# A change to a kernel

A Trainium2 kernel in Tile. Each change is traced through the code before it is run; then its result is given, and at the end why.

## The inputs

From the reference program:

~~~python
D_MODEL = 1024
BATCH = 1
SEQ = 256
DEPTH = 2
GRID_W = 64
CTX_LEN = 256
N_MIXERS = 3
N_MOD = 9
FFN_HIDDEN = 256 * ((8 * D_MODEL + 767) // 768)
FFN_RESIDUAL = 0.5
DN_HEAD_DIM = 128
DN_HEADS = D_MODEL // DN_HEAD_DIM
DN_CONV = 5
DN_CHUNK = 64
SWA_HEAD_DIM = 64
SWA_HEADS = D_MODEL // SWA_HEAD_DIM
SWA_KV_HEADS = SWA_HEADS // 4
WINDOW = 128
ATTN_BLOCK = 128
RET_HEADS = 4
RET_QK_DIM = D_MODEL // RET_HEADS
RET_V_DIM = 2 * RET_QK_DIM
RET_CHUNK = 128
ROPE_BASE = 10000.0
EPS = 1e-6
D_RNN = 1024
RNN_BLOCKS = 16
RNN_BLOCK = D_RNN // RNN_BLOCKS
CONV_WIDTH = 4
LRU_C = 8.0
N_HEADS = 16
QK_NOPE = 64
QK_ROPE = 32
V_HEAD = 64
Q_LORA = 384
KV_LORA = 256
ROPE_THETA = 10000.0
Q_BLOCK = 128
D_MIX = N_HEADS * V_HEAD
IN_WIDTH = 2 * D_RNN + Q_LORA + KV_LORA + QK_ROPE + 2 * D_MIX
D_FF = 3 * D_MODEL
FFN_CONV_WIDTH = 3
ALPHA = (2 * DEPTH) ** 0.25
BETA = (8 * DEPTH) ** -0.25
NEG_INF = -1e30
_drawn_inputs = setup_inputs
def setup_inputs(seed=0):
    out = dict(first_inputs(seed))
    for name, value in second_inputs(seed + 1).items():
        if name != "x":
            out[name + "_2"] = value
    return out
def setup_inputs(seed=0):
    import zlib
    import numpy as np
    out = dict(_drawn_inputs(seed))
    spreads = {}
    factors = {'norm_g': 6.241,
     'dn_o_gain': 8.0,
     'swa_q_gain': 8.0,
     'swa_k_gain': 8.0,
     'swa_sink': 8.0,
     'conv_b_2': 4.044,
     'gx_b_2': 8.0,
     'ga_b_2': 8.0,
     'q_norm_g_2': 8.0,
     'kv_norm_g_2': 8.0,
     'ffn_conv_b_2': 6.07}
    for name, (base, spread) in spreads.items():
        noise = np.random.default_rng([zlib.crc32(name.encode()), seed]).standard_normal(out[name].shape)
        drawn = base * np.exp(spread * noise) if base else spread * noise
        out[name] = __import__('jax').numpy.asarray(drawn.astype(out[name].dtype))
    for name, factor in factors.items():
        out[name] = (out[name] * factor).astype(out[name].dtype)
    return out
~~~

## The kernel

This version passes the check below. Parts that the changes do not touch are left out, as marked.

~~~python
import math
from contextlib import ExitStack
import concourse.bass as bass
import concourse.tile as tile
from concourse import mybir
from concourse._compat import with_exitstack
F32 = mybir.dt.float32
F32R = mybir.dt.float32r
BF16 = mybir.dt.bfloat16
I32 = mybir.dt.int32
AF = mybir.ActivationFunctionType
ALU = mybir.AluOpType
AX = mybir.AxisListType
P = 128
# ... lines 15 to 17 left out
NJ = 22
DN_H = 8
def f(ap):
    return ap.bitcast(F32)
def const_table():
# ... lines 23 to 25 left out
    c = {}
    c["ident"] = (j == t)
    c["ones"] = np.ones((P, P))
    c["tri_f"] = (j <= t)
    c["tri_b"] = (j >= t)
# ... lines 31 to 41 stand in the diff
        if w < 32:
            r[b * 64 + w + 32, o] = -1.0
        else:
            r[b * 64 + w - 32, o] = 1.0
    c["rot64"] = r
# ... lines 47 to 58 left out
    cols = (tok % 64).astype(np.float32)
    ang = np.concatenate([rows[:, None] * inv[None, :], cols[:, None] * inv[None, :]], axis=1)
# ... lines 61 to 64 left out
    cols_, off, parts = {}, 0, []
    for k, v in c.items():
        v = np.asarray(v, dtype=np.float32)
        cols_[k] = (off, v.shape[1])
        off += v.shape[1]
        parts.append(v)
    return cols_, np.ascontiguousarray(np.concatenate(parts, axis=1))
def bf_table():
# ... lines 73 to 76 left out
    parts = [
# ... lines 78 to 81 left out
    return np.ascontiguousarray(np.concatenate([np.asarray(p, np.float32) for p in parts], axis=1)).astype(ml_dtypes.bfloat16)
CONST_COLS = const_table()[0]
# ... lines 84 to 87 left out
PAR_SPEC = [
    ("norm_g", 48), ("ada_b", 144), ("dn_conv", 120), ("dn_o_gain", 1), ("swa_q_gain", 1), ("swa_k_gain", 1),
    ("conv_w_2", 64), ("conv_b_2", 16), ("gx_b_2", 16), ("ga_b_2", 16), ("lru_lambda_2", 16),
    ("q_norm_g_2", 6), ("kv_norm_g_2", 4), ("ln1_g_2", 16), ("ln1_b_2", 16), ("ffn_conv_w_2", 288),
    ("ffn_conv_b_2", 96), ("ln2_g_2", 16), ("ln2_b_2", 16), ("cond", 16),
# ... lines 93 to 103 left out
def layouts(a):
# ... lines 105 to 112 left out
    par = {n: vec(np.asarray(a[n])) for n, _ in PAR_SPEC if n in a and n not in ("swa_q_gain", "swa_k_gain")}
    par.update(swa_q_gain=gq, swa_k_gain=gk, cond=cond)
    o["par"] = np.ascontiguousarray(np.concatenate([par[n] for n, _ in PAR_SPEC], axis=1))
    row = np.concatenate([a["dn_dt_bias"].reshape(-1), a["dn_a_log"].reshape(-1), a["swa_sink"].reshape(-1)])
# ... lines 117 to 160 left out
def weave(items, extra):
    out, at = [], 0
    for n, it in enumerate(items):
# ... lines 164 to 166 left out
        at = upto
# ... lines 168 to 177 left out
    for part, e in zip(DN_ORDER, extra):
# ... lines 179 to 205 left out
class Ker:
    def __init__(self, ctx, tc, I, out):
        self.tc, self.I, self.out = tc, I, out
# ... lines 209 to 220 left out
        self.threads, self.done = [], set()
        self.order, self.at, self.loaded = pieces(), 0, 0
        self.fed, self.solving = set(), 0
        self.dm, self.cv, self.ahead = [], [], NRAW - 2
    def note(self, eng, op, a, k):
# ... lines 226 to 231 left out
        cols = sum(1 for x in ins if math.prod(x.shape[1:]) == 1)
# ... lines 233 to 270 left out
    def need(self, *aps, b=0, p=0, s=0, when=None, e=None):
        return aps, b, p, s, when, e
    def free_of(self, kind):
        return self.pools[kind][1] - len(self.live[kind])
    def spawn(self, gen, prio):
        self.threads.append([prio, self.n, gen, self.need()])
        self.n += 1
        self.threads.sort(key=lambda t: t[:2])
    def run(self):
        while self.threads:
            best = None
            for th in self.threads:
                aps, b, p, s, when, e = th[3]
# ... lines 284 to 301 left out
    def get(self, kind, shape, dt=F32):
# ... lines 303 to 307 left out
    def free(self, *tiles):
        for t in tiles:
            for s in self.live.values():
                if t.tensor.name in s:
                    s.remove(t.tensor.name)
                    break
            else:
                raise AssertionError(t.tensor.name)
    def bank(self):
        return self.get("p", (P, 512))
    def blk(self, dt=F32, shape=(P, 512)):
        return self.get("b", shape, dt)
    def small(self, n=64):
        return self.get("s", (P, 64))[:, :n]
    def par(self, name, i=None, n=1):
        o, w = PAR_COLS[name]
        if i is None:
            return self.par_t[:, o:o + w]
        return self.par_t[:, o + i:o + i + n]
    def cload(self, t, names):
        cols = [CONST_COLS[n] for n in names]
        lo, hi = cols[0][0], cols[-1][0] + cols[-1][1]
        self.nc.sync.dma_start(t[:, :hi - lo], self.I["const"][:, lo:hi])
        return [t[:, o - lo:o - lo + w] for o, w in cols]
    def flex(self, n):
        now = self.clock["tensor"]
        d = max(now, self.clock["vector"]) + 65 + 1.04 * n
        g = max(now, self.clock["gpsimd"]) + 60 + 2.28 * n + (BIAS if self.solving else 0)
        return self.nc.vector if d <= g else self.nc.gpsimd
    def source(self, key):
        I, n = self.I, key[0]
        if n in ("ada", "w1"):
            return I[n][key[1], key[2], key[3]] if n == "w1" else I[n][key[1], key[2], key[3]], 1024
        if n == "w2":
            lo, hi = 1024 * key[4], min(1024 * key[4] + 1024, NJ * P)
# ... lines 343 to 357 left out
    def fill(self):
        while self.loaded < len(self.order) and self.free_of("r") and len(self.dm) < self.ahead:
# ... lines 360 to 363 left out
            if len(src.shape) == 3:
                dst = dst.rearrange("p (t c) -> p t c", t=src.shape[1])
            self.nc.sync.dma_start(dst, src)
            self.dm.append((key, t, n))
            self.loaded += 1
    def convert(self):
        while self.free_of("w"):
            e = next((e for e in self.dm if e[0][0] != "ada"), None)
            if e is None:
# ... lines 373 to 376 left out
            h, lo = w[:, 0], w[:, 1]
            self.nc.scalar.copy(h[:, :n], t[:, :n])
            self.flex(n).tensor_tensor(lo[:, :n], t[:, :n], f(h[:, :n]), ALU.subtract)
            self.free(t)
            self.cv.append((key, h, lo))
            self.fill()
    def modulation(self, until=None):
        while self.order[self.at][0] == "ada" and until not in self.fed:
            self.fill()
            k, t, _ = self.dm.pop(0)
            assert k == self.order[self.at], (k, self.order[self.at])
            self.at += 1
            yield self.need(t, p=1)
            self.ada(k[1], k[2], k[3], t)
    def pull(self, *key):
        yield from self.modulation()
        assert self.order[self.at] == key, (self.order[self.at], key)
        self.at += 1
        self.fill()
        self.convert()
        k, h, lo = self.cv.pop(0)
        assert k == key
        self.fill()
        yield self.need(lo)
        return h, lo
    def mm3(self, ps, wh, wl, xh, xl, start, stop):
        nc = self.nc
        nc.tensor.matmul(ps, wh, xh, start=start, stop=False)
        nc.tensor.matmul(ps, wh, xl, start=False, stop=False)
        nc.tensor.matmul(ps, wl, xh, start=False, stop=stop)
    def linear(self, ps, W, nk, X, first=0, total=None, off=0, done=True):
# ... lines 408 to 413 stand in the diff
        if done:
            self.free(W[0])
    def linear2(self, n, keys, X):
        W, B = [], []
        for key in keys:
            w = yield from self.pull(*key)
            W.append(w)
        yield self.need(p=2)
        B = [self.bank() for _ in keys]
        for k in range(8):
            xh, xl = X[k]
            w = slice(k * P, k * P + P)
            yield self.need(xl)
            for (wh, wl), ps in zip(W, B):
# ... lines 428 to 430 left out
        return B
    def tile_out(self, n, key, X):
        W = yield from self.pull(*key)
        yield self.need(p=1)
        ps = self.bank()
        yield from self.linear(ps[:, :n], W, len(X), X)
        return ps
    def split(self, y, h, lo):
        self.nc.scalar.copy(h, y)
# ... lines 440 to 445 stand in the diff
            return t[:, 0], t[:, 1]
        return self.blk(F32R), self.blk(F32R)
    def free_pairs(self, X):
        for h, l in X:
# ... lines 450 to 452 left out
    def setup(self):
        nc, I = self.nc, self.I
        keep = lambda n, shape, dt=F32: self.keep.tile(list(shape), dt, name=n)
# ... lines 456 to 460 left out
        nc.sync.dma_start(c0, I["par"][:, o:o + w])
        nc.vector.memset(self.cond, 0.0)
        nc.scalar.activation(self.cond[:, :, 0:2], c0.rearrange("p (k r) -> p k r", r=2), AF.Silu)
        for k in range(8):
            nc.sync.dma_start(self.x[k], I["xt"][:, k])
        self.ident, self.ones = self.cload(keep("io", (P, 256)), ["ident", "ones"])
        nc.sync.dma_start(self.par_t, I["par"])
# ... lines 468 to 470 left out
        self.row = keep("row", (P, 48))
        nc.sync.dma_start(self.row, I["row"])
        self.half = keep("half", (P, 8))
        nc.vector.memset(self.half, 0.5)
# ... lines 475 to 479 left out
        nc.vector.tensor_scalar(self.cw, self.par("dn_conv"), 0.5, None, ALU.mult)
        self.hgain = keep("hgain", (P, 1))
        nc.vector.tensor_scalar(self.hgain, self.par("dn_o_gain"), 0.5, None, ALU.mult)
        self.gq = keep("gq", (P, 1))
        nc.vector.tensor_scalar(self.gq, self.par("swa_q_gain"), 0.125, None, ALU.mult)
# ... lines 485 to 491 left out
    def c4(self, t):
        return t.rearrange("p (c n) -> p c n", n=P)
# ... lines 494 to 497 left out
        ps = self.aps
# ... lines 499 to 506 left out
    def ada_end(self, i, slot, ps):
        nc = self.nc
        yield self.need(b=1)
# ... lines 510 to 512 left out
        yield self.need(t, p=1)
        pt = self.bank()
# ... lines 515 to 531 left out
    def has(self, *keys):
        return lambda: all(k in self.done for k in keys)
    def stat(self, k, lo, hi):
# ... lines 535 to 539 left out
        elif k == 7:
            self.last = sq
        else:
            self.flex(n).tensor_tensor(self.acc[:, :n], self.acc[:, :n], sq[:, :n], ALU.add)
            self.free(sq)
    def norm(self, i, sub, segs):
        nc = self.nc
        lo, hi = segs[0][0], segs[-1][1]
        n = hi - lo
        nch = n // P
        yield self.need(self.acc, p=1)
        st = self.bank()
        for m, t in enumerate((self.acc, self.last)):
# ... lines 553 to 557 left out
        self.free(self.acc, self.last)
# ... lines 559 to 563 left out
        nc.vector.tensor_tensor(dg[:, :n].rearrange("p (c t) -> p c t", t=P),
                                self.ident.unsqueeze(1).to_broadcast([P, nch, P]),
                                r[:, 0:nch].unsqueeze(2).to_broadcast([P, nch, P]), ALU.mult)
        self.free(r)
        yield from self.modulation((i, 3 * sub + 1))
        yield self.need(dg, p=1, when=self.has(("ada", i, 3 * sub), ("ada", i, 3 * sub + 1)))
        bc = self.bank()
        nc.tensor.matmul(bc[:, :n], self.ones, dg[:, :n])
        self.free(dg)
        T, X = [], []
        for k in range(10):
            if k < 8:
                t = self.blk()
                nc.vector.tensor_tensor(t[:, :n], self.x[k][:, lo:hi], bc[:, :n], ALU.mult)
                for a, b, w in segs:
                    nc.scalar.activation(t[:, a - lo:b - lo], t[:, a - lo:b - lo], AF.Identity,
                                         scale=self.gs[i][sub][:, k, w:w + 1], bias=self.mod[i][3 * sub][:, k, w:w + 1])
                T.append((t, self.pair(n)))
                nc.scalar.copy(T[k][1][0], t[:, :n])
            if k >= 2:
                t, (h, l) = T[k - 2]
                self.flex(n).tensor_tensor(l, t[:, :n], f(h), ALU.subtract)
                self.free(t)
                X.append((h, l))
        self.free(bc)
        return X
    def residual(self, k, ps, i, slot, segs, nxt):
        lo = segs[0][0]
        for a, b, w in segs:
            self.nc.vector.scalar_tensor_tensor(self.x[k][:, a:b], ps[:, a - lo:b - lo],
                                                self.mod[i][slot][:, k, w:w + 1], self.x[k][:, a:b], ALU.mult, ALU.add)
        if nxt:
            self.stat(k, *nxt)
# ... lines 597 to 603 stand in the diff
            else:
                pp = []
# ... lines 606 to 619 stand in the diff
            for m in range(3):
                W = yield from self.pull("w2", i, which, k, m)
                if m == 0:
                    yield self.need(p=1)
                    ps = self.bank()
                yield from self.linear(ps[:, :n], W, min(8, NJ - 8 * m), G, 8 * m, NJ)
            yield self.need(when=self.has(("ada", i, slot)))
            self.residual(k, ps[:, :n], i, slot, segs, nxt)
            self.free(ps)
        self.free_pairs(G)
    def gates(self, ps):
        nc = self.nc
        abt = self.blk()
        nc.scalar.copy(abt[:32], ps[:32])
        self.free(ps)
        yield self.need(abt, p=1)
        pt = self.bank()
        for c in range(4):
            nc.tensor.transpose(pt[:, 32 * c:32 * c + 32], abt[:32, c * P:(c + 1) * P], self.ident[:32, :32])
        self.free(abt)
        ab = pt[:, :128].rearrange("p (c n) -> p c n", n=32)
        bc = lambda o: self.row[:, o:o + 8].unsqueeze(1).to_broadcast([P, 4, 8])
        pre, u, l, den, z2, na = (self.small() for _ in range(6))
        v4 = lambda t, d: t[:, 32 * d:32 * d + 32].rearrange("p (c h) -> p c h", h=8)
        self.G = {n: self.small() for n in ("beta", "g", "gcc", "e1", "e2", "al")}
        beta, g, gcc, e1, e2, al = (self.G[n] for n in ("beta", "g", "gcc", "e1", "e2", "al"))
        for d in range(2):
            nc.vector.tensor_tensor(v4(pre, d), ab[:, :, 16 * d:16 * d + 8], bc(8 * d), ALU.add)
            nc.scalar.activation(v4(beta, d), ab[:, :, 16 * d + 8:16 * d + 16], AF.Exp, scale=-1.0)
        self.free(pt)
# ... lines 650 to 653 left out
        for d in range(2):
            nc.vector.scalar_tensor_tensor(v4(g, d), v4(l, d), -1.0,
                                           na[:, 8 * d:8 * d + 8].unsqueeze(1).to_broadcast([P, 4, 8]), ALU.mult, ALU.mult)
        self.free(pre, u, l, den, z2, na)
        yield self.need(g, p=1)
# ... lines 659 to 669 left out
        self.done.add("gates")
    def softplus(self, pre, u, l, den, z2):
        nc = self.nc
        nc.vector.scalar_tensor_tensor(u, pre, -1.0, pre, ALU.mult, ALU.max)
        nc.scalar.activation(u, u, AF.Exp, scale=-1.0)
# ... lines 675 to 688 left out
    def dn_tile(self, t, ps, s, name):
        nc = self.nc
        yield self.need(ps, b=2, e="scalar")
        acc = self.blk()
        pv = ps.rearrange("p (s t) -> p s t", s=2)
        av = acc.rearrange("p (s t) -> p s t", s=2)
        tap = lambda d: self.cw[:, 24 * d + t:24 * d + t + 1]
        nc.scalar.activation(acc, ps, AF.Copy, scale=tap(2))
# ... lines 697 to 702 left out
        yield self.need(acc, b=1, e="scalar")
        th = self.blk()
        nc.scalar.activation(th, acc, AF.Tanh)
        yield self.need(th, e="vector")
# ... lines 707 to 709 left out
    def dn_first(self, h, s):
        nc = self.nc
        yield self.need(s=2, when=lambda: "kf" in s)
# ... lines 713 to 725 left out
        yield self.need(k, p=1)
        kt = turned(k)
        yield self.need(kt, b=2, e="scalar")
        squares(kt, ssk)
        yield self.need(kt, b=1, e="scalar")
# ... lines 731 to 733 left out
        yield self.need(k, p=1)
# ... lines 735 to 737 left out
        yield self.need(ssk, s=2, e="vector", when=self.has("gates"))
# ... lines 739 to 747 left out
        yield self.need(b=1)
        dg = s["dg"] = self.blk(F32, (P, 8, 32))
        DM = []
        for d in range(2):
# ... lines 752 to 757 left out
            nt = s["nt", d] = self.blk()
# ... lines 759 to 762 left out
            mask = self.bf("ge" if d == 0 else "le").unsqueeze(1).to_broadcast([P, 4, P])
            nc.vector.tensor_tensor(self.c4(dm), self.c4(gb), mask, ALU.add)
            yield self.need(dm, b=1, e="scalar")
            for c in range(4):
                nc.scalar.activation(self.ch(dm, c), self.ch(dm, c), AF.Exp, bias=self.gcol("gcc", d, c, h))
# ... lines 768 to 770 left out
            yield self.need(dm, nt)
            self.flex(512).tensor_tensor(nt, nt, dm, ALU.mult)
            yield self.need(nt, e="vector" if d == 0 else "scalar")
            for b in range(4):
                r = slice(32 * b, 32 * b + 32)
                src = self.c4(nt)[r, :, r]
# ... lines 777 to 779 left out
                else:
                    nc.scalar.copy(dst, src)
            DM.append(dm)
        self.free(kk)
        self.spawn(self.dn_solve(h, s), 1)
        yield self.need(when=lambda: "qf" in s)
        q = s["qf"]
        yield self.need(q, p=2)
# ... lines 788 to 792 left out
        yield self.need(qt, b=1, e="scalar")
# ... lines 794 to 800 left out
        for d in range(2):
            yield self.need(s["qg", d])
            self.flex(512).tensor_tensor(s["qg", d], q, s["qg", d], ALU.mult)
        self.free(q)
        yield self.need(when=lambda: "vf" in s)
        v = s["vf"]
        yield self.need(v, p=1)
        vt = turned(v)
        self.free(v)
        yield self.need(vt, nk, b=1, e="vector")
        s["v"] = self.blk()
        nc.vector.tensor_tensor(self.c4(s["v"]), self.c4(vt), nk.unsqueeze(2).to_broadcast([P, 4, P]), ALU.mult)
        self.free(vt, nk)
        self.done.add(("first", h))
    def dn_solve(self, h, s):
        nc = self.nc
        dg = s["dg"]
        yield self.need(dg, b=1, when=lambda: self.free_of("r") > 0)
# ... lines 819 to 821 left out
        tr = self.blk()
        t = tr[:32, :256]
        d1 = self.dr.tile([8, P, 32], F32, tag="d1", name=self.nm("d1"))
        nc.sync.dma_start(d1.rearrange("s p i -> p s i"), dg)
# ... lines 826 to 902 stand in the diff
        yield self.need(when=self.has(("first", h)))
        ps = yield from prod(tt, s["v"])
        yield self.need(ps, b=1, e="vector")
        u = s["u", d] = self.blk()
        nc.vector.tensor_tensor(c4(u), c4(ps), cc[:, 4 * d:4 * d + 4].unsqueeze(2).to_broadcast([P, 4, P]), ALU.mult)
        self.free(ps)
        yield self.need(b=1)
# ... lines 910 to 919 stand in the diff
        cc = s["c"]
        yield self.need(when=self.has(("inv", h, 0), ("inv", h, 1)))
        self.free(s["k"], s["v"])
        yield self.need(b=2, p=3, s=1)
# ... lines 924 to 967 left out
        on = V[0]
        nc.vector.tensor_tensor(self.c4(on), self.c4(o), rs.unsqueeze(2).to_broadcast([P, 4, P]), ALU.mult)
        self.free(o, V[1])
        yield self.need(on, p=1)
        ps = self.bank()
        for c in range(4):
            nc.tensor.transpose(self.ch(ps, c), self.ch(on, c), self.ident)
        nc.scalar.activation(on, ps, AF.Copy, scale=self.hgain)
        self.free(ps, s["c"], s["ss"], sso)
        self.OT[h] = on
        self.done.add(("ot", h))
        yield self.need(when=self.has(("z", h)))
        self.flex(512).tensor_tensor(on, on, self.Z[h], ALU.mult)
        self.free(self.Z[h])
        yield self.need(on, b=2, when=self.has("dnx"))
        self.Y[h] = self.pair(512)
        self.split(on, *self.Y[h])
        self.free(on)
        self.done.add(("y", h))
    def deltanet(self, X, i, segs, nxt):
        nc = self.nc
        away = self.dr.tile([P, 8, 512], F32, tag="away", name=self.nm("away"))
# ... lines 990 to 1004 stand in the diff
        self.spawn(self.gates(ps), 0)
        def heads(h):
            yield self.need(b=ROOM, s=2, when=self.has(("mz", h - FLIGHT)) if h >= FLIGHT else None)
            s = {"h": h}
            for name, t in (("kf", 8 + h), ("qf", h), ("vf", 16 + h)):
                ps = yield from self.tile_out(512, ("dn_in", 0, t), X)
                self.spawn(self.dn_tile(t, ps, s, name), 5)
                if name == "kf":
                    self.spawn(self.dn_first(h, s), 3)
        def silu(h, ps):
            yield self.need(ps, b=1, e="scalar")
            z = self.Z[h] = self.blk()
            nc.scalar.activation(z, ps, AF.Tanh, scale=0.5)
# ... lines 1018 to 1020 left out
            self.done.add(("z", h))
        def gate(h):
            yield self.need(b=6)
            ps = yield from self.tile_out(512, ("dn_in", 0, 24 + h), X)
            self.spawn(silu(h, ps), 5)
        for what, h in sum(DN_ORDER, []):
            yield from (heads(h) if what == "h" else gate(h))
        yield self.need()
        self.free_pairs(X)
        self.done.add("dnx")
        yield self.need(b=8 + 16)
        self.x = [self.blk() for _ in range(8)]
        for k in range(8):
            nc.sync.dma_start(self.x[k], away[:, k])
        for k in range(8):
            yield self.need(when=self.has(*[("y", h) for h in range(8)]))
            ps = yield from self.tile_out(512, ("dn_out", 0, k), self.Y)
# ... lines 1038 to 1044 stand in the diff
        cos, sin = self.cload(cs, ["swa_cos", "swa_sin"])
        rot, = self.cload(rb[:, :P], ["rot64"])
        bd64, = self.cload(rb[:, P:], ["bd64"])
        kpad = [[self.blk() for s in range(2)] for g in range(4)]
        for g in range(4):
# ... lines 1050 to 1063 left out
        def rope(y, out):
# ... lines 1065 to 1068 left out
            t, t2 = t[:, :256], t[:, 256:]
            self.flex(256).tensor_tensor(t, y, cos, ALU.mult)
            nc.vector.tensor_tensor(t2, ps[:, :256], sin, ALU.mult)
            self.free(ps)
            self.flex(256).tensor_tensor(out, t, t2, ALU.add)
            self.free(t)
        def keys(t, ps):
# ... lines 1076 to 1081 left out
            nc.vector.tensor_copy(rx.rearrange("p (n d) -> p n d", d=64), r.unsqueeze(2).to_broadcast([P, 8, 64]))
            self.free(r)
            yield self.need(rx, p=1)
            bc = self.bank()
            for c in range(4):
                nc.tensor.matmul(self.ch(bc, c), self.ch(rx, c), self.ident)
            self.free(rx)
            nc.scalar.activation(y, ps, AF.Copy, scale=self.par("swa_k_gain"))
            self.free(ps)
            nc.vector.tensor_tensor(y, y, bc, ALU.mult)
            self.free(bc)
            yield from rope(y[:, 256:512], y[:, 256:512])
            for s in range(2):
                for o in range(2):
                    (nc.scalar.copy if o else nc.vector.tensor_copy)(kpad[2 * t + s][o][64 * o:64 * o + 64, :], y[64 * s:64 * s + 64, :])
            self.free(y)
            self.done.add(("k", t))
        def queries(t, ps):
            yield self.need(b=3)
            sq, q = self.blk(), self.blk()
            nc.scalar.activation(q[:, :256], ps[:, :256], AF.Copy, scale=self.gq)
# ... lines 1103 to 1112 left out
        def block(t, b, q, r):
# ... lines 1114 to 1120 left out
            for s in range(2):
                sp = self.bank()
                nc.tensor.matmul(sp, q, kpad[g][s], start=True, stop=False)
                lo = 384 if b == 0 else 256
# ... lines 1125 to 1143 left out
            for s in range(2):
# ... lines 1145 to 1148 left out
                pt = self.blk()
# ... lines 1150 to 1165 left out
        B = yield from self.linear2(512, [("swa_qk", 0, 8), ("swa_qk", 0, 9)], X)
# ... lines 1167 to 1191 left out
        for k in range(8):
            W = yield from self.pull("swa_out", 0, k)
# ... lines 1194 to 1236 left out
        nc.scalar.activation(self.cos, n, AF.Sin, scale=-1.0, bias=hp)
        self.free(rn)
        yield self.need(s=5)
# ... lines 1240 to 1247 left out
    def x2(self, k):
        return self.x[k][:, 256:512]
    def split_x(self):
        X = []
        for k in range(8):
            p = self.pair(256)
            self.split(self.x2(k), *p)
            X.append(p)
        return X
    def add_norm(self, k, ps, scale):
        nc = self.nc
        x = self.x2(k)
        nc.vector.scalar_tensor_tensor(x, ps, scale / ALPHA, x, ALU.mult, ALU.add)
        if k == 0:
# ... lines 1262 to 1265 left out
            nc.scalar.activation(self.shift[:, :256], b[:, :256], AF.Copy, scale=1.0 / P)
            self.free(b)
        self.flex(256).tensor_tensor(x, x, self.shift[:, :256], ALU.subtract)
        s = self.blk()
        if k in (0, 7):
            nc.scalar.copy(s[:, :256], x)
            nc.scalar.activation(s[:, 256:], x, AF.Square)
            if k:
                self.last = s
# ... lines 1275 to 1277 left out
        else:
            nc.scalar.activation(s[:, 256:], x, AF.Square)
            self.flex(256).tensor_tensor(self.acc[:, :256], self.acc[:, :256], x, ALU.add)
            self.flex(256).tensor_tensor(self.acc[:, 256:], self.acc[:, 256:], s[:, 256:], ALU.add)
            self.free(s)
    def layer_norm(self, g, b, last=False):
        nc = self.nc
        yield self.need(self.acc, p=1)
        st = self.bank()
        for m, t in enumerate((self.acc, self.last)):
# ... lines 1288 to 1291 left out
        self.free(self.acc, self.last)
# ... lines 1293 to 1297 left out
        nc.vector.scalar_tensor_tensor(sq, sq, EPS / ALPHA ** 2, rs[:, 0:2], ALU.add, ALU.subtract)
# ... lines 1299 to 1301 left out
        nc.vector.tensor_tensor(self.c4(dg), self.ident.unsqueeze(1).to_broadcast([P, 4, P]),
                                rs.unsqueeze(2).to_broadcast([P, 4, P]), ALU.mult)
        self.free(r)
        yield self.need(dg, p=1)
        bc = self.bank()
# ... lines 1307 to 1323 stand in the diff
        nc = self.nc
        out = []
        yield self.need(p=2, s=1)
        st = self.bank()
        sqs = []
        for m in range(n):
            ps = yield from self.tile_out(256, ("w_in", l, first + m), X)
            y, sq = self.blk(), self.blk()
            nc.scalar.activation(sq[:, :256], ps[:, :256], AF.Square)
            nc.scalar.activation(y[:, :256], ps[:, :256], AF.Copy, scale=self.par(gain, l * n + m))
            self.free(ps)
            p = self.pair(256)
            self.split(y[:, :256], *p)
            self.free(y)
            out.append(p)
            sqs.append(sq)
# ... lines 1340 to 1350 left out
    def rope(self, y, out):
        nc = self.nc
        yield self.need(y, p=1, b=1)
        ps = self.bank()
        nc.tensor.matmul(ps[:, :256], self.rot32, y)
        t = self.blk()
        self.flex(256).tensor_tensor(t[:, :256], y, self.cos, ALU.mult)
# ... lines 1358 to 1361 left out
    def keys_rope(self, ps):
        nc = self.nc
        yield self.need(b=2)
        kr = self.blk()
        nc.scalar.copy(kr[:, :256], ps[:, :256])
        self.free(ps)
        yield from self.rope(kr[:, :256], lambda t, t2: nc.vector.tensor_tensor(kr[64:96, 256:], t[64:96], t2[64:96], ALU.add))
        yield self.need(kr)
        for t in range(8):
            nc.scalar.copy(self.K[t][64:96], kr[64:96, 256:].unsqueeze(1).to_broadcast([32, 2, 256]))
        self.free(kr)
        self.done.add(("kr", self.l))
    def query_rope(self, t, ps):
        nc = self.nc
        yield self.need(b=2)
        y = self.blk()
        nc.scalar.copy(y[:, :256], ps[:, :256])
# ... lines 1379 to 1386 left out
    def recurrence(self, l, t, ps, bd):
# ... lines 1388 to 1390 left out
        tap = lambda d: self.par("conv_w_2", l * 32 + d * 8 + t)
# ... lines 1392 to 1406 left out
        nc.scalar.activation(th, th, AF.Tanh, scale=ns, bias=ns)
# ... lines 1408 to 1419 left out
        yield self.need(when=self.has(*[("rnn", l, t) for t in range(8)]))
# ... lines 1421 to 1430 left out
    def attend(self, l, t, rq):
        nc = self.nc
        Q, K, V = self.Q[t], self.K[t], self.V
        yield self.need(Q, K, rq, p=2, b=2, s=1)
# ... lines 1435 to 1463 left out
        for s in range(2):
# ... lines 1465 to 1468 left out
            pt = self.blk()
# ... lines 1470 to 1484 left out
        yield self.need(o, b=1, when=self.has(("gate", l, t)))
# ... lines 1486 to 1491 left out
        self.M[t] = self.pair(256)
# ... lines 1493 to 1495 left out
    def mixer(self, l, X):
        nc, I = self.nc, self.I
        self.l = l
        yield self.need(when=self.has("columns"))
        self.Q = [self.blk(F32, (P, 2, 256)) for _ in range(8)]
        self.K = [self.blk(F32, (P, 2, 256)) for _ in range(8)]
        self.T, self.GG, self.TB, self.M = ([None] * 8 for _ in range(4))
# ... lines 1503 to 1508 left out
        ps = yield from self.tile_out(256, ("w_in", l, 5), X)
# ... lines 1510 to 1526 left out
        for t2 in range(6):
            W = yield from self.pull("w_uq", l, t2)
# ... lines 1529 to 1540 left out
        yield self.need(when=self.has(("scan", l)))
# ... lines 1542 to 1549 left out
        for t4 in range(2):
            W = yield from self.pull("w_uk", l, t4)
            for s in range(4):
# ... lines 1553 to 1555 left out
                yield from self.linear(ps[:, :256], W, 2, kvl, off=256 * s, done=(s == 3))
                for e in range(2):
                    r = slice(64 * e, 64 * e + 64)
# ... lines 1559 to 1561 left out
        for k in range(2):
            w = yield from self.pull("w_uv", l, k)
            Wv.append(w)
        self.V = [self.blk() for _ in range(4)]
        for c in range(2):
            for n in range(2):
                yield self.need(p=1)
                ps = self.bank()
                for k in range(2):
                    xh, xl = kvl[k]
                    w = slice(512 * n, 512 * n + 512)
                    self.mm3(ps, self.ch(xh, c), self.ch(xl, c), Wv[k][0][:, w], Wv[k][1][:, w], k == 0, k == 1)
                    yield
                nc.scalar.activation(self.V[2 * c + n], ps, AF.Copy, scale=rk[:, c:c + 1])
# ... lines 1576 to 1578 left out
        yield self.need(when=self.has(("kr", l), *[("qr", l, t) for t in range(4)]))
        for t in range(8):
            yield self.need(b=4)
            self.spawn(self.attend(l, t, rq), 2)
            for a in range(2):
                ps = yield from self.tile_out(256, ("w_in", l, (22, 30)[a] + t), X)
# ... lines 1585 to 1587 left out
                nc.scalar.activation(dst, ps[:, :256], AF.Tanh, scale=0.5)
                self.free(ps)
            self.done.add(("gate", l, t))
        self.free_pairs(X)
        for k in range(8):
            W = yield from self.pull("w_out", l, k)
            yield self.need(p=1)
            ps = self.bank()
            for t in range(8):
                if k == 0:
                    yield self.need(when=self.has(("m", l, t)))
                yield self.need(self.M[t][1])
                xh, xl = self.M[t]
                w = slice(t * P, t * P + P)
                self.mm3(ps[:, :256], W[0][:, w], W[1][:, w], xh, xl, t == 0, t == 7)
            self.free(W[0])
            yield from self.add_norm(k, ps[:, :256], 0.5)
            self.free(ps)
        self.free_pairs(self.M)
        self.free(*self.V, rq, rk)
        X = yield from self.layer_norm(("ln1_g_2", 8 * l), ("ln1_b_2", 8 * l))
# ... lines 1609 to 1640 stand in the diff
                W = yield from self.pull("w_down", l, k, m)
                if m == 0:
                    yield self.need(p=1)
                    ps = self.bank()
                yield from self.linear(ps[:, :256], W, 8, G, 8 * m, 24)
            yield from self.add_norm(k, ps[:, :256], 1.0)
            self.free(ps)
        self.free_pairs(G)
        X = yield from self.layer_norm(("ln2_g_2", 8 * l), ("ln2_b_2", 8 * l), last=(l == 1))
        return X
    def main(self, upto):
        both, lat = (CTX, LAT), (LAT,)
# ... lines 1653 to 1656 left out
        for i in range(2):
# ... lines 1658 to 1668 left out
            if i == 1:
                self.spawn(self.columns(), 4)
# ... lines 1671 to 1675 left out
        X = self.split_x()
# ... lines 1677 to 1683 left out
SOLVE_DVE = ()
# ... lines 1685 to 1691 left out
def block_stack_kernel(ctx, tc, I, out, upto=99):
# ... lines 1693 to 1696 left out
    K.spawn(K.main(upto), 9)
# ... lines 1698 to 1711 left out
    I = {k[3:]: nc.dram_tensor(k, v.shape, _mybir.dt.from_np(v.dtype), kind="ExternalInput").ap() for k, v in arrays.items()}
# ... lines 1713 to 1718 left out
~~~

## The check

Each version is built for the chip and then run in the instruction-level simulator with its race detector on. The run must end, and the outputs must be finite and agree with the reference within bounds. A version can fail by a data race, a semaphore race, a deadlock, NaN or inf, wrong values, a read of memory that it has not written, or a refusal by the build. The simulator fills memory that was never written with NaN and refuses most reads of bytes that still belong to an earlier tile. Tile gives a tile its slot at its first write; tiles of one tag take their slots in the order in which the code first writes them, while other ready work may be reordered; a deadlock over slots is found when the kernel is built.

## Change 1, to the kernel above

~~~diff
--- before.py
+++ after.py
@@ -31,11 +31,8 @@
     c["sfx_f"] = (j > t)
     c["sfx_b"] = (j < t)
     c["bd64"] = (j // 64 == t // 64)
-    s64 = (j // 64 == t // 64) & (j // 32 != t // 32)
-    c["b64_f"] = s64 & (j // 32 > t // 32)
-    c["b64_b"] = s64 & (j // 32 < t // 32)
-    c["b128_f"] = (j // 64 > t // 64)
-    c["b128_b"] = (j // 64 < t // 64)
+    c["odd16"] = (i % 32 >= 16)[:, None]
+    c["even16"] = (i % 32 < 16)[:, None]
     r = np.zeros((P, P))
     for o in range(P):
         b, w = divmod(o, 64)
@@ -408,6 +405,8 @@
         total = nk if total is None else total
         for k in range(nk):
             w = slice(off + k * P, off + (k + 1) * P)
+            if X[first + k] is None:
+                yield self.need(when=lambda: X[first + k] is not None)
             xh, xl = X[first + k]
             yield self.need(xl)
             self.mm3(ps, W[0][:, w], W[1][:, w], xh, xl, first + k == 0, first + k == total - 1)
@@ -440,6 +439,14 @@
         n = math.prod(y.shape[1:])
         psum = y.space == bass.MemoryType.PSUM
         (self.nc.vector if psum else self.flex(n)).tensor_tensor(lo, y, f(h), ALU.subtract)
+    def parts(self, y, out, n):
+        cols = math.prod(y.shape[1:])
+        yield self.need(y, b=1 if cols == 256 else 2, e="scalar")
+        h, lo = self.pair(cols)
+        self.nc.scalar.copy(h, y)
+        yield self.need(h)
+        self.flex(cols).tensor_tensor(lo, y, f(h), ALU.subtract)
+        out[n] = (h, lo)
     def pair(self, n):
         if n == 256:
             t = self.blk(F32R, (P, 2, 256))
@@ -597,7 +604,16 @@
     def ffn(self, i, which, X, segs, nxt):
         nc = self.nc
         n = segs[-1][1] - segs[0][0]
-        G = []
+        G = [None] * NJ
+        def gated(j, pp):
+            yield self.need(pp[0], b=1, e="scalar")
+            g = self.blk()
+            nc.scalar.activation(g[:, :n], pp[0][:, :n], AF.Silu)
+            yield self.need(g, pp[1], e="vector")
+            nc.vector.tensor_tensor(g[:, :n], g[:, :n], pp[1][:, :n], ALU.mult)
+            self.free(*pp)
+            yield from self.parts(g[:, :n], G, j)
+            self.free(g)
         for j in range(NJ):
             if j == 0:
                 pp = yield from self.linear2(n, [("w1", i, which, 0), ("w1", i, which, NJ)], X)
@@ -606,14 +622,7 @@
                 for s in range(2):
                     ps = yield from self.tile_out(n, ("w1", i, which, s * NJ + j), X)
                     pp.append(ps)
-            g = self.blk()
-            nc.scalar.activation(g[:, :n], pp[0][:, :n], AF.Silu)
-            nc.vector.tensor_tensor(g[:, :n], g[:, :n], pp[1][:, :n], ALU.mult)
-            self.free(*pp)
-            p = self.pair(n)
-            self.split(g[:, :n], *p)
-            self.free(g)
-            G.append(p)
+            self.spawn(gated(j, pp), 5)
         self.free_pairs(X)
         slot = 6 * which + 2
         for k in range(8):
@@ -826,77 +835,129 @@
         nc.sync.dma_start(x, d1.rearrange("s (b j) i -> (s b) (j i)", b=4))
         yield self.need(x)
         self.free(dg)
-        xv = x.rearrange("s (j i) -> s j i", i=32)
-        for j in range(1, 31):
-            m = 31 - j
-            eng = nc.gpsimd if h not in SOLVE_DVE else nc.vector
-            tv = t[:, :m * j].rearrange("s (a b) -> s a b", b=j)
-            eng.tensor_tensor(tv, xv[:, j + 1:, j:j + 1].to_broadcast([32, m, j]),
-                              xv[:, j:j + 1, 0:j].to_broadcast([32, m, j]), ALU.mult)
-            eng.tensor_tensor(xv[:, j + 1:, 0:j], xv[:, j + 1:, 0:j], tv, ALU.add)
-            yield self.need(x, e=eng.name)
+        def part(j0, j1, i0, i1):
+            return bass.AP(tensor=x.tensor, offset=x.offset + 32 * j0 + i0,
+                           ap=[list(x.ap[0]), [16 * 33, 2], [32, j1 - j0], [1, i1 - i0]])
+        for j in range(1, 15):
+            m = 15 - j
+            tv = t[:, :2 * m * j].rearrange("s (e a b) -> s e a b", e=2, b=j)
+            low = part(j + 1, 16, 0, j)
+            nc.gpsimd.tensor_tensor(tv, part(j + 1, 16, j, j + 1).to_broadcast([32, 2, m, j]),
+                                    part(j, j + 1, 0, j).to_broadcast([32, 2, m, j]), ALU.mult)
+            nc.gpsimd.tensor_tensor(low, low, tv, ALU.add)
+            yield self.need(x, e="gpsimd")
         self.free(tr)
         self.solving -= 1
         nc.vector.memset(x[:, 0:1024:33], 1.0)
         yield self.need(x)
         d2 = self.dr.tile([8, P, 32], F32, tag="d2", name=self.nm("d2"))
         nc.sync.dma_start(d2.rearrange("s (b j) i -> (s b) (j i)", b=4), x)
-        yield self.need(b=1)
+        yield self.need(b=2)
         self.free(xr)
-        back = self.blk(F32, (P, 8, 32))
-        nc.sync.dma_start(back, d2.rearrange("s p i -> p s i"))
+        back = self.blk(F32, (P, 2, 8, 32))
+        nc.sync.dma_start(back[:, 0], d2.rearrange("s p i -> p s i"))
         self.fill()
-        yield self.need(back, when=self.has(("mz", h - 2)))
-        mz = self.mz[h % 2]
+        self.spawn(self.dn_join(h, s, back), 2)
+    def dn_join(self, h, s, back):
+        nc = self.nc
+        a, at = back[:, 0], back[:, 1]
+        quarter = lambda n: slice(32 * n, 32 * n + 32)
+        yield self.need(a, b=1, e="vector")
+        tmp = self.blk()
+        t0 = tmp[:, 0:128].rearrange("p (c i) -> p c i", i=16)
+        t1 = tmp[:, 128:256].rearrange("p (c i) -> p c i", i=32)
+        t2 = tmp[:, 256:512].rearrange("p (c i) -> p c i", i=64)
+        nc.vector.transpose(at, a)
+        yield self.need(at, p=1)
+        ps = self.bank()
+        pv = ps[:, :128].rearrange("p (c i) -> p c i", i=16)
+        for b in range(4):
+            r = slice(32 * b, 32 * b + 16)
+            for c in range(8):
+                nc.tensor.matmul(pv[quarter(b), c], at[r, c], a[r, c, 0:16])
+        yield self.need(ps, e="vector")
+        nc.vector.tensor_scalar(t0, pv, self.odd16, None, ALU.mult)
+        self.free(ps)
+        yield self.need(t0, p=1)
+        ps = self.bank()
+        pv = ps[:, :128].rearrange("p (c i) -> p c i", i=16)
+        for b in range(4):
+            for c in range(8):
+                nc.tensor.matmul(pv[quarter(b), c], at[quarter(b), c], t0[quarter(b), c])
+        yield self.need(ps, e="vector")
+        nc.vector.scalar_tensor_tensor(a[:, :, 0:16], a[:, :, 0:16], self.even16, pv, ALU.mult, ALU.add)
+        self.free(ps)
+        nc.vector.transpose(at, a)
+        yield self.need(at, when=self.has(("mz", h - 2)))
+        mz, xf = self.mz[h % 2], self.xf[:, h % 2]
+        M, MT = (a[:, 0:4], at[:, 4:8]), (at[:, 0:4], a[:, 4:8])
         for d in range(2):
-            yield self.need(back, e="vector")
             for b in range(4):
-                r = slice(32 * b, 32 * b + 32)
-                (nc.vector.tensor_copy if b % 2 else nc.scalar.copy)(self.c4(mz[d])[r, :, r], back[r, 4 * d:4 * d + 4])
-        self.free(back)
+                r = quarter(b)
+                if b // 2 == d:
+                    nc.vector.tensor_copy(xf[r, :, quarter(b % 2)], M[d][r])
+                (nc.scalar.copy if b % 2 else nc.vector.tensor_copy)(self.c4(mz[d])[r, :, r], MT[d][r])
+        yield self.need(p=1)
+        ps = self.bank()
+        pv = ps[:, :128].rearrange("p (c i) -> p c i", i=32)
+        fg = [(d, 2 * q + d, 2 * q + 1 - d) for d in range(2) for q in range(2)]
+        N = [self.c4(s["nt", d]) for d in range(2)]
+        for d, f, g in fg:
+            for c in range(4):
+                nc.tensor.matmul(pv[quarter(g), c], N[d][quarter(f), c, quarter(g)], M[d][quarter(f), c])
+        yield self.need(ps, e="vector")
+        nc.vector.tensor_copy(t1, pv)
+        self.free(ps)
+        yield self.need(t1, p=1)
+        ps = self.bank()
+        pv = ps[:, :256].rearrange("p (m c i) -> p m c i", m=2, i=32)
+        for d, f, g in fg:
+            for c in range(4):
+                if f // 2 == d:
+                    nc.tensor.matmul(pv[quarter(g), 0, c], MT[d][quarter(g), c], t1[quarter(g), c])
+        for d, f, g in fg:
+            for c in range(4):
+                nc.tensor.matmul(pv[quarter(f), 1, c], t1[quarter(g), c], MT[d][quarter(g), c])
+        yield self.need(ps, e="vector")
         for d in range(2):
+            r = quarter(1 + d)
+            nc.vector.tensor_copy(xf[r, :, quarter(d)], pv[r, 0])
+        for d, f, g in fg:
+            (nc.scalar.copy if d else nc.vector.tensor_copy)(self.c4(mz[d])[quarter(f), :, quarter(g)], pv[quarter(f), 1])
+        self.free(ps)
+        yield self.need(self.xf, p=1)
+        ps = self.bank()
+        pv = ps[:, :256].rearrange("p (c i) -> p c i", i=64)
+        FG = [(d, slice(64 * d, 64 * d + 64), slice(64 * (1 - d), 64 * (1 - d) + 64)) for d in range(2)]
+        for d, F, G in FG:
+            for c in range(4):
+                nc.tensor.matmul(pv[G, c], N[d][F, c, G], xf[F, c])
+        yield self.need(ps, e="vector")
+        nc.vector.tensor_copy(t2, pv)
+        self.free(ps, back)
+        yield self.need(t2, *mz, p=1)
+        ps = self.bank()
+        pv = ps[:, :256].rearrange("p (c i) -> p c i", i=64)
+        for d, F, G in FG:
+            for c in range(4):
+                nc.tensor.matmul(pv[F, c], t2[G, c], self.c4(mz[d])[G, c, G])
+        yield self.need(ps, e="vector")
+        for d, F, G in FG:
+            (nc.scalar.copy if d else nc.vector.tensor_copy)(self.c4(mz[d])[F, :, G], pv[F])
+        self.free(ps, tmp)
+        for d in range(2):
+            self.free(s["nt", d])
             self.spawn(self.dn_inverse(h, d, s, mz[d]), 2)
         self.spawn(self.dn_scan(h, s), 1)
-    def dn_inverse(self, h, d, s, a):
+    def dn_inverse(self, h, d, s, tt):
         nc = self.nc
         cc, c4 = s["c"], self.c4
-        mb = lambda m: m.unsqueeze(1).to_broadcast([P, 4, P])
         def prod(lhs, rhs):
             yield self.need(lhs, rhs, p=1)
             ps = self.bank()
             for c in range(4):
                 nc.tensor.matmul(self.ch(ps, c), self.ch(lhs, c), self.ch(rhs, c))
             return ps
-        def added(lhs, rhs, m, out=None):
-            ps = yield from prod(lhs, rhs)
-            yield self.need(ps, e="vector", b=0 if out is not None else 1)
-            out = self.blk() if out is None else out
-            nc.vector.tensor_tensor(out, ps, m, ALU.add)
-            self.free(ps)
-            return out
-        def masked(lhs, rhs, mask):
-            ps = yield from prod(lhs, rhs)
-            yield self.need(ps, b=1, e="vector")
-            t = self.blk()
-            nc.vector.tensor_tensor(c4(t), c4(ps), mb(mask), ALU.mult)
-            self.free(ps)
-            return t
-        nt = s["nt", d]
-        yield self.need(a, b=4, e="vector")
-        at = self.blk()
-        nc.vector.transpose(at, a)
-        m1, m1t = (a, at) if d == 0 else (at, a)
-        t1 = yield from masked(nt, m1, self.b64[d])
-        m2 = yield from added(m1t, t1, m1)
-        m2t = yield from added(t1, m1t, m1t)
-        self.free(at, t1)
-        self.done.add(("mz", h, d))
-        if ("mz", h, 1 - d) in self.done:
-            self.done.add(("mz", h))
-        t2 = yield from masked(nt, m2, self.b128[d])
-        self.free(nt, m2)
-        tt = yield from added(t2, m2t, m2t, m2t)
-        self.free(t2)
         yield self.need(b=2)
         ke = self.blk()
         self.flex(512).tensor_tensor(c4(ke), c4(s["k"]), self.gall("e1", d, h), ALU.mult)
@@ -910,10 +971,13 @@
         kd = s["kd", d] = self.blk()
         self.flex(512).tensor_tensor(c4(kd), c4(s["k"]), self.gall("e2", d, h), ALU.mult)
         ps = yield from prod(ke, tt)
+        self.done.add(("mz", h, d))
+        if ("mz", h, 1 - d) in self.done:
+            self.done.add(("mz", h))
         yield self.need(ps, e="scalar")
-        nc.scalar.copy(tt, ps)
-        s["w", d] = tt
-        self.free(ps, ke)
+        nc.scalar.copy(ke, ps)
+        s["w", d] = ke
+        self.free(ps)
         self.done.add(("inv", h, d))
     def dn_scan(self, h, s):
         nc = self.nc
@@ -990,15 +1054,15 @@
         for k in range(8):
             nc.sync.dma_start(away[:, k], self.x[k])
         self.free(*self.x)
-        c1, c2 = self.blk(), self.blk()
+        c1, c2, c3 = self.blk(), self.blk(), self.blk()
         a = self.cload(c1, ["tri_f", "tri_b", "sfx_f", "sfx_b"])
         self.tri, self.sfx = a[:2], a[2:]
-        a = self.cload(c2, ["b64_f", "b64_b", "b128_f", "b128_b"])
-        self.b64, self.b128 = a[:2], a[2:]
+        self.odd16, self.even16 = self.cload(c2[:, :2], ["odd16", "even16"])
         self.mz = [[self.blk() for d in range(2)] for _ in range(2)]
-        for m in self.mz:
+        for m in (*self.mz, [c3]):
             for t in m:
                 nc.gpsimd.memset(t, 0.0)
+        self.xf = c3.rearrange("p (h c i) -> p h c i", h=2, i=64)
         self.done |= {("mz", -1), ("mz", -2)}
         self.OT, self.Z, self.Y = [None] * 8, [None] * 8, [None] * 8
         ps = yield from self.tile_out(512, ("dn_in", 0, 32), X)
@@ -1038,7 +1102,7 @@
             self.residual(k, ps, i, 5, segs, nxt)
             self.free(ps)
         self.free_pairs(self.Y)
-        self.free(c1, c2, *self.mz[0], *self.mz[1], *self.G.values())
+        self.free(c1, c2, c3, *self.mz[0], *self.mz[1], *self.G.values())
     def swa(self, X, i, segs, nxt):
         nc = self.nc
         cs, rb = self.blk(), self.blk()
@@ -1307,17 +1371,20 @@
         nc.tensor.matmul(bc, self.ones, dg)
         self.free(dg)
         X = []
-        for k in range(8):
-            x = self.x2(k)
-            nc.vector.tensor_tensor(x, x, bc[:, :256], ALU.mult)
-            nc.vector.tensor_tensor(x, x, bc[:, 256:], ALU.add)
-            nc.scalar.activation(x, x, AF.Identity, scale=self.par(g[0], g[1] + k), bias=self.par(b[0], b[1] + k))
-            if last:
-                nc.sync.dma_start(self.out[:, k], x)
-            else:
-                p = self.pair(256)
-                self.split(x, *p)
-                X.append(p)
+        for k in range(10):
+            if k < 8:
+                x = self.x2(k)
+                nc.vector.tensor_tensor(x, x, bc[:, :256], ALU.mult)
+                nc.vector.tensor_tensor(x, x, bc[:, 256:], ALU.add)
+                nc.scalar.activation(x, x, AF.Identity, scale=self.par(g[0], g[1] + k), bias=self.par(b[0], b[1] + k))
+                if last:
+                    nc.sync.dma_start(self.out[:, k], x)
+                else:
+                    X.append(self.pair(256))
+                    nc.scalar.copy(X[k][0], x)
+            if k >= 2 and not last:
+                h, lo = X[k - 2]
+                self.flex(256).tensor_tensor(lo, self.x2(k - 2), f(h), ALU.subtract)
         self.free(bc)
         return X
     def latent(self, l, first, n, gain, X):
@@ -1609,32 +1676,37 @@
         return X
     def conv_ffn(self, l, X):
         nc = self.nc
-        G = []
+        G = [None] * 24
+        def half(t, ps, a):
+            tap = lambda d: self.par("ffn_conv_w_2", l * 144 + d * 48 + t)
+            yield self.need(ps, e="scalar")
+            nc.scalar.activation(a, ps[:, :256], AF.Identity, scale=tap(2), bias=self.par("ffn_conv_b_2", l * 48 + t))
+            for d in range(2):
+                yield self.need(a, e="vector")
+                o = 2 - d
+                nc.vector.scalar_tensor_tensor(a[:, o:], ps[:, :256 - o], tap(d), a[:, o:], ALU.mult, ALU.add)
+            self.free(ps)
+        def gate(j, ps, cb):
+            a = cb[:, :256]
+            yield from half(j, ps, a)
+            yield self.need(a, e="scalar")
+            nc.scalar.activation(a, a, AF.Gelu_apprx_tanh)
+        def value(j, ps, cb):
+            a, b = cb[:, :256], cb[:, 256:]
+            yield from half(24 + j, ps, b)
+            yield self.need(a, b)
+            self.flex(256).tensor_tensor(a, a, b, ALU.mult)
+            yield from self.parts(a, G, j)
+            self.free(cb)
         for j in range(24):
             B = None
             if j == 0:
                 B = yield from self.linear2(256, [("w_up", l, 0), ("w_up", l, 24)], X)
+            yield self.need(b=1)
             cb = self.blk()
-            for s in range(2):
-                t = 24 * s + j
-                if B:
-                    ps = B[s]
-                else:
-                    ps = yield from self.tile_out(256, ("w_up", l, t), X)
-                a = cb[:, 256 * s:256 * s + 256]
-                tap = lambda d: self.par("ffn_conv_w_2", l * 144 + d * 48 + t)
-                nc.scalar.activation(a, ps[:, :256], AF.Identity, scale=tap(2), bias=self.par("ffn_conv_b_2", l * 48 + t))
-                for d in range(2):
-                    o = 2 - d
-                    nc.vector.scalar_tensor_tensor(a[:, o:], ps[:, :256 - o], tap(d), a[:, o:], ALU.mult, ALU.add)
-                self.free(ps)
-            a, b = cb[:, :256], cb[:, 256:]
-            nc.scalar.activation(a, a, AF.Gelu_apprx_tanh)
-            self.flex(256).tensor_tensor(a, a, b, ALU.mult)
-            g = self.pair(256)
-            self.split(a, *g)
-            self.free(cb)
-            G.append(g)
+            for s, part in enumerate((gate, value)):
+                ps = B[s] if B else (yield from self.tile_out(256, ("w_up", l, 24 * s + j), X))
+                self.spawn(part(j, ps, cb), 5)
         self.free_pairs(X)
         for k in range(8):
             for m in range(3):
~~~

### Trace

1. The diff, hunk by hunk.
- `const_table`: four masks go; `odd16`, `even16` come, one column each.
- `linear`: holds until `X[first + k]` exists.
- `parts`: new generator that fills `out[n]` with a hi/lo pair.
- `ffn`: gating moves into spawned `gated` threads; `G` is pre-sized.
- `dn_solve`: the solve works on two 16×16 blocks; `back` becomes (P, 2, 8, 32).
- `dn_join`: new; small matmuls into PSUM banks `ps`, copies into `mz`, `xf`, `tmp`.
- `dn_inverse`: works on `mz[d]` directly; the `("mz", h)` mark moves later.
- `deltanet`: block `c3` holds `xf`; `c2[:, :2]` holds the masks.
- `layer_norm`: the `lo` subtraction lags two trips.
- `conv_ffn`: `gate` and `value` threads share `cb`.

2. Is `i` defined in `const_table`? Lines 23 to 25 are left out, so this is not decided. `cload(c2[:, :2], ...)` spans two adjacent columns and writes both before use.

3. `linear`, `parts`, `ffn`. The lambda reads `k` while the generator is suspended at that `k`, so the binding is right. `out[n]` is set after the subtraction is traced, and `self.free(g)` follows it. `self.free_pairs(G)` comes after `linear` has waited on all 22 entries. Closed.

4. `part` in `dn_solve`. Dim 0 is `x.ap[0]`. The step 528 = 16·32 + 16 moves to the second diagonal block within the partition. Trip j=1: `low` starts at 64, 14 rows, 1 column; `tv` holds 28 elements. Trip j=7: 2·8·7 = 112, the maximum, under 256. Trip j=14: offset 480 + 528 + 14 = 1022, under 1024. Each of the 32 partitions is read and written by its own lane. In bounds.

5. First matmul loop of `dn_join`: `nc.tensor.matmul(pv[quarter(b), c], at[r, c], a[r, c, 0:16])`, with `r = slice(32 * b, 32 * b + 16)` and one `ps = self.bank()` before both loops.
- b=0: operands on partitions 0–15, output on 0–31, columns 16c to 16c+15.
- b=1: operands start at 32, output on 32–63.
- b=3: operands start at 96, output on 96–127.
The Trainium skill, "TensorE: Matmul & The Clock Gate", says the row tile follows the operands' start partition and the column tile the output's, at 0/32/64/96, and that matmuls on distinct tiles run concurrently. The tiles are (0,0), (32,32), (64,64), (96,96): four row tiles writing one bank.

6. Does anything separate them? The last matmul of b=0 (c=7) is followed directly by the first of b=1; no `yield`, no other engine's access, no second bank lies between. Tile gives two TensorE instructions queue order only, which its page calls not enough for two writes from different row tiles into one bank; its stated safe form is one PSUM tile per row tile. The Trainium skill, "PSUM — Partial Sum Buffer", quotes the vendor that different row tiles cannot access one bank at the same time and that software must synchronise them. In-order completion of matmuls does not stop their overlap.

7. Do the disjoint quadrants close it? In this loop each row tile writes its own quadrant. The same page allows different column tiles to share a bank, and its measured collision for two TensorE writes is on one bank × quadrant, while the vendor rule it quotes is per bank. This loop breaks the per-bank rule but not the per-quadrant one. The later loops are checked for a same-quadrant case.

8. Later loops, with `fg` = (0,0,1), (0,2,3), (1,1,0), (1,3,2).
- Second loop: tiles (32b, 32b) again, one bank.
- Third: row `f`, column `g`: four row tiles, four output quadrants, one bank.
- Fourth bank, first half: `f // 2 == d` holds for (0,0,1) and (1,3,2): row 1 into quadrant 1, then row 2 into quadrant 2, columns 0–127.
- Fourth bank, second half: row `g`, output `quarter(f)`, columns 128–255: row 1 into quadrant 0, row 3 into quadrant 2, row 0 into quadrant 1, row 2 into quadrant 3.
Quadrant 2 of that bank receives four writes from row tile 2, then four small matmuls into quadrant 0, then four writes from row tile 3. Quadrant 1 receives writes from row tiles 1 and 0. No semaphore wait stands between them, and the outputs are 32 fp32 columns wide. This is the same bank × quadrant from different row tiles, so even the narrower reading is broken here.
- The last two loops use row halves 0 and 64 into one bank, different halves of the output.

9. Are all PSUM reads of written bytes? Loop 1 writes 128 partitions × 128 columns, all read by `tensor_scalar(t0, pv, self.odd16, ...)`. The fourth bank's `pv[r, 0]` is read for quadrants 1 and 2, both written; `pv[quarter(f), 1]` covers f = 0, 2, 1, 3, all written. `xf` and `mz` are zeroed by `memset` first. No unwritten read appears.

10. Values. With `a` = [[A, 0], [N21, D]], loop 1 yields `a[:, 0:16] @ A`, lower half N21·A; `odd16` keeps it. Loop 2 gives `a @ t0` = [0; D·N21·A], added to `even16`·`a`. That is the block inverse, given that both directions are stored lower-triangular, which left-out lines decide. For `xf`: d=0 fills partitions 0–63, d=1 fills 64–127, with off-diagonal blocks at (1,0) and (2,1) after `quarter(1 + d)`, `quarter(d)`; the other blocks stay zero for every head. The shapes agree.

11. `mz` reuse. `("mz", h)` is now set after `prod(ke, tt)`, the last traced read of `tt`; `dn_join` of h+2 waits on it before writing `mz` and `xf`. `s["w", d] = ke` keeps `mz` from being freed early. Closed.

12. `layer_norm`. Trip k=2 subtracts for `x2(0)`, trip 9 for `x2(7)`; `X[k]` exists from trip k. Every `lo` is written.

13. `conv_ffn`. `value` multiplies `a` by `b` and must be traced after the Gelu in `gate`. `self.need(a, b)` has no `when`; the order rests on `run`, whose lines 284 to 301 are left out. `gate` is spawned one `tile_out` earlier for j ≥ 1 and sorts first, but j=0 spawns both together. A wrong order would give wrong values; this stays possible, not shown.

14. Weighing. The row-tile sharing of one PSUM bank is in the printed code on every schedule: from step 5 on in the per-bank sense, and in the fourth bank on a shared quadrant. It is met in the first DeltaNet head, ahead of `conv_ffn`. A build refusal for the 16-row operands or a slot deadlock is possible but follows from no printed line. The forecast is a PSUM bank conflict between TensorE writes from different row tiles in `dn_join`.

Verdict before the run: it fails with a data race (chance of passing: 30 in 100).

### Result

The version failed with a data race.

~~~text
PsumBankConflict: PSUM bank conflict (core 0): PE WRITE(p_591_3694) and the earlier PE WRITE(p_591_3694) both use PSUM bank 4, partitions 64-95, and nothing orders them: the earlier instruction is PE instruction #2234 and engine PE is only synchronized with PE instructions through #2205. PSUM collision: two Tensor Engine matmuls from different row tiles (stationary operands at SBUF partitions 64 and 96, tiling mode 32x32) write the same PSUM bank quadrant (partitions 64-95 and 64-95) without ordering. The PE array runs different row tiles of one tiling mode concurrently; on trn2 this is NRT error 1004 (PSUM_COLLISION) at 4 or more fp32 columns per matmul and silently wrong sums at 1-2 columns.
Prior Instruction I-3702 :  PE Matmult out=[dt.float32@p_591_3694_set+32864:[[512, 32], [1, 32]]] in=[dt.float32@b_565_3478_set+32992:[[512, 32], [1, 32]], dt.float32@b_556_3424_set+32992:[[512, 32], [1, 32]]] start_tensor_calc=True stop_tensor_calc=True tile_size=(32, 32) tile_position=(64, 64) 
Current Instruction I-3707 :  PE Matmult out=[dt.float32@p_591_3694_set+32896:[[512, 32], [1, 32]]] in=[dt.float32@b_556_3424_set+49408:[[512, 32], [1, 32]], dt.float32@b_565_3478_set+49280:[[512, 32], [1, 32]]] start_tensor_calc=True stop_tensor_calc=True tile_size=(32, 32) tile_position=(96, 64) 
~~~

## Trying a fix

Step 8 of the trace found this fault. The message's bank 4, partitions 64-95, is quadrant 2 of the fourth bank: stationary operands at 64 (I-3702) and 96 (I-3707), both in tile p_591_3694. A separate PSUM tile for each half cures this and the like pair on quadrant 1.

~~~diff
--- before.py
+++ after.py
@@ -909,21 +909,21 @@
         nc.vector.tensor_copy(t1, pv)
         self.free(ps)
-        yield self.need(t1, p=1)
-        ps = self.bank()
-        pv = ps[:, :256].rearrange("p (m c i) -> p m c i", m=2, i=32)
+        yield self.need(t1, p=2)
+        ps, pt = self.bank(), self.bank()
+        pv, qv = (t[:, :128].rearrange("p (c i) -> p c i", i=32) for t in (ps, pt))
         for d, f, g in fg:
             for c in range(4):
                 if f // 2 == d:
-                    nc.tensor.matmul(pv[quarter(g), 0, c], MT[d][quarter(g), c], t1[quarter(g), c])
+                    nc.tensor.matmul(pv[quarter(g), c], MT[d][quarter(g), c], t1[quarter(g), c])
         for d, f, g in fg:
             for c in range(4):
-                nc.tensor.matmul(pv[quarter(f), 1, c], t1[quarter(g), c], MT[d][quarter(g), c])
-        yield self.need(ps, e="vector")
+                nc.tensor.matmul(qv[quarter(f), c], t1[quarter(g), c], MT[d][quarter(g), c])
+        yield self.need(ps, pt, e="vector")
         for d in range(2):
             r = quarter(1 + d)
-            nc.vector.tensor_copy(xf[r, :, quarter(d)], pv[r, 0])
+            nc.vector.tensor_copy(xf[r, :, quarter(d)], pv[r])
         for d, f, g in fg:
-            (nc.scalar.copy if d else nc.vector.tensor_copy)(self.c4(mz[d])[quarter(f), :, quarter(g)], pv[quarter(f), 1])
-        self.free(ps)
+            (nc.scalar.copy if d else nc.vector.tensor_copy)(self.c4(mz[d])[quarter(f), :, quarter(g)], qv[quarter(f)])
+        self.free(ps, pt)
         yield self.need(self.xf, p=1)
         ps = self.bank()
~~~

In each bank every quadrant now has one row tile: rows 1 and 2 write quadrants 1 and 2 of `ps`, rows 1, 3, 0 and 2 write quadrants 0, 2, 1 and 3 of `pt`. `dn_join` briefly holds two banks and none while it waits; `dn_scan` already asks for three. The other loops have one row tile per quadrant. The unguarded order of `gate` and `value` in `conv_ffn` may still give wrong values. Chance of passing: 73 in 100.

The patched version passed the check.

The pass confirms that two banks clear the report and that no other fault of this check was behind it; the patched version was not run on a chip. The patch cures the fault and gives up one more bank, with no added wait between the halves. The forecast's "none while it waits" holds where `dn_join` waits for banks, as at `yield self.need(t1, p=2)`; at `yield self.need(ps, pt, e="vector")` both banks are held.

## Why change 1 failed

The deciding rule comes from the message: different row tiles of one tiling mode may not write one bank quadrant unordered. Disjoint columns do not lift it. Before the change, the printed products of `dn_inverse` used all 128 partitions, so no two row tiles met in a bank.

The Trainium skill, "PSUM — Partial Sum Buffer", gives the case as measured, and these outputs are wide enough for its error, so the failing version could raise it on a chip too. The stricter per-bank vendor rule is not applied by the message; several row tiles still share a bank on separate quadrants.

The trace in hindsight. Steps 7 and 8 decided it and hold. The per-bank sharing of steps 5, 6 and 14 drew no report, and the patched version keeps it: the checker goes by quadrant, as step 7 allowed.

Steps 2, 10 and 13 rested on left-out lines. The patched version has those lines unchanged, and its pass settles the block inverse and the Gelu order for the simulator only; it also shows that `i` is defined and that the build takes the 16-row operands. The slot deadlock that step 14 left possible is ruled out for the failing version by its own build, which came before its run, and for the patched version, which holds one bank more there, by the pass.

To carry over. When a change packs row-tiled matmuls of one tiling mode into one PSUM bank, list for each output quadrant the start partitions of the operands that write it. Writes from two different row tiles of one tiling mode to one bank quadrant can collide even at disjoint columns, unless a wait or an explicit drain orders them or each has its own bank.
